# A change to a kernel

A Trainium2 kernel in raw Bass. Each change is traced through the code before it is run; then its result is given, and at the end why.

## The inputs

From the reference program:

~~~python
D_MODEL = 1024
BATCH = 1
SEQ = 1024
DEPTH = 1
N_META = 16
D_CONV = D_MODEL
CONV_WIDTH = 31
HG_HEADS = 8
HG_DK = 128
HG_DV = D_MODEL // HG_HEADS
D_HK = HG_HEADS * HG_DK
D_HV = HG_HEADS * HG_DV
CHUNK = 64
EPS = 1e-6
SPLIT_SIZES = (D_CONV, D_CONV, D_CONV, D_HK, D_HK, D_HV, D_HV, D_MODEL, D_MODEL)
D_IN = D_CONV * 3 + D_HK * 2 + D_HV * 2 + D_MODEL * 2
_first_inputs = first_inputs
_narrow_inputs = first_inputs
LEFT_CHUNKS = 8
BAND = (LEFT_CHUNKS + 1) * CHUNK
ATT_HEAD_DIM = 64
ATT_HEADS = D_MODEL // 128
ATT_WIDTH = ATT_HEADS * ATT_HEAD_DIM
REL_CLIP = 128
CONV_CH = D_MODEL // 4
CONV_K = 3
SG_WIDTH = D_MODEL // 4
SG_GROUPS = 4
SG_GROUP_DIM = SG_WIDTH // SG_GROUPS
SG_BLOCK = 128
GROUP_DIM = 64
MIX_WIDTH = ATT_WIDTH + CONV_CH + SG_WIDTH
N_GROUPS = MIX_WIDTH // GROUP_DIM
IN_WIDTH = 3 * ATT_WIDTH + 3 * CONV_CH + 2 * SG_WIDTH
D_FF = 4 * D_MODEL
_first_inputs_2 = second_inputs
_narrow_inputs_2 = second_inputs
D_MIX = D_MODEL
OFF_Q = 0
def setup_inputs(seed=0):
    out = dict(first_inputs(seed))
    for name, value in second_inputs(seed + 1).items():
        if name != "x":
            out[name + "_2"] = value
    for name, value in third_inputs(seed + 2).items():
        if name != "x":
            out[name + "_3"] = value
    return out
def setup_inputs(seed=0):
    import zlib
    import numpy as np
    out = dict(_drawn_inputs(seed))
    spreads = {}
    factors = {'rel_bias_2': 2.765}
    for name, (base, spread) in spreads.items():
        noise = np.random.default_rng([zlib.crc32(name.encode()), seed]).standard_normal(out[name].shape)
        drawn = base * np.exp(spread * noise) if base else spread * noise
        out[name] = __import__('jax').numpy.asarray(drawn.astype(out[name].dtype))
    for name, factor in factors.items():
        out[name] = (out[name] * factor).astype(out[name].dtype)
    return out
~~~

## The kernel

This version passes the check below. Parts that the changes do not touch are left out, as marked.

~~~python
from contextlib import ExitStack
import numpy as np
import concourse.bass as bass
from concourse import mybir
F = mybir.dt.float32
FR = mybir.dt.float32r
I32 = mybir.dt.int32
ACT = mybir.ActivationFunctionType
ALU = mybir.AluOpType
AX = mybir.AxisListType.X
ADD, SUB, MUL, MAX, MIN = ALU.add, ALU.subtract, ALU.mult, ALU.max, ALU.min
COPY, SQUARE, EXP, SQRT = ACT.Copy, ACT.Square, ACT.Exp, ACT.Sqrt
# ... lines 13 to 15 left out
KT = 8
META = 16
TM = T + META
TAPS = 31
HIST = TAPS - 1
EPS = 1e-6
# ... lines 22 to 26 left out
BAND = 640
# ... lines 28 to 43 left out
    CONSTS[_name] = (_n, _w)
    _n += _w
NCONST = _n
# ... lines 47 to 60 stand in the diff
DOWN_FIRST = ((0, 0), (0, 1), (0, 2), (1, 0), (1, 1), (1, 2), (0, 3), (1, 3))
class Signal:
    def __init__(self, sem, at, draft):
        self.sem, self.at, self.draft, self.n = sem, at, draft, 0
    def tick(self, *key, by=1):
        self.n += by
        assert not self.draft or key not in self.at, key
        self.at[key] = self.n
        return self.sem, by
# ... lines 70 to 80 left out
class Signals:
    def __init__(self, new):
# ... lines 83 to 86 left out
        self.hi, self.lo = new("weight_hi"), new("weight_lo")
        self.gemm, self.h_used = new("product_done"), new("tile_used")
        self.h_hi, self.h_lo_v, self.h_lo_p = new("tile_hi"), new("tile_lo_dve"), new("tile_lo_pool")
        self.ev, self.ev_v = new("evacuated_act"), new("evacuated_dve")
# ... lines 91 to 96 stand in the diff
        self.cv_pe, self.cv_act, self.cv_dve = new("conv_products"), new("conv_act"), new("conv_dve")
        self.sp_pe, self.sp_act, self.sp_dve = new("spatial_products"), new("spatial_act"), new("spatial_dve")
        self.gn_pe, self.gn_act, self.gn_dve = new("group_sums"), new("group_act"), new("group_dve")
        self.at_pe, self.at_act, self.at_dve = new("attention_products"), new("attention_act"), new("attention_dve")
        self.sc_dve = new("short_conv_dve")
        self.ml_act, self.ml_dve = new("mlp_hi"), new("mlp_dve")
# ... lines 103 to 113 left out
    def of(self, *key):
        return self.at[key]
# ... lines 116 to 127 left out
    def add(self, job):
        self.jobs.append(job)
        return job
# ... lines 131 to 136 left out
def pause(n):
    for _ in range(n):
        yield
# ... lines 140 to 145 left out
def flat(ap):
    return ap.rearrange("p a b -> p (a b)")
# ... lines 148 to 152 left out
def fp(ap):
    return ap.bitcast(F)
def program(nc, A, tables, draft):
    ctx = ExitStack()
    def new(name):
        return Signal(ctx.enter_context(nc.semaphore(name)), tables.setdefault(name, {}), draft)
# ... lines 159 to 161 left out
    raw = sb("raw", [P, 2, KT * 128])
    wh = sb("wh", [P, 2, KT * 128], FR)
    wl = sb("wl", [P, 2, KT * 128], FR)
    hh = sb("hh", [P, KT, TM], FR)
    hl = sb("hl", [P, KT, TM], FR)
    vec = sb("vec", [P, NVEC])
    cst = sb("cst", [P, NCONST])
    rr = sb("rr", [P, 2, 9])
    gmix = sb("gmix", [P, 8])
    O = X = MX = Y = B0 = sb("B0", [P, KT, T])
    psum = ctx.enter_context(nc.psum_tensor("psum", [P, 8, 512], F))
# ... lines 173 to 202 left out
    with ExitStack() as s:
# ... lines 204 to 207 left out
        bias = sb("bias", [P, 2, BAND], F, s)
# ... lines 209 to 227 left out
    with ExitStack() as s:
# ... lines 229 to 233 left out
        row = sb("row", [4, 2, T], F, s)
# ... lines 235 to 246 left out
    with ExitStack() as s:
        xc = sb("xc", [P, 8, T], F, s)
    with ExitStack() as s:
        hdh3 = sb("hdh3", [P, 4, T], FR, s)
        hdl3 = sb("hdl3", [P, 4, T], FR, s)
        t7 = sb("t7", [P, 6, T], F, s)
        R7 = sb("R7", [P, T], F, s)
        acc7 = sb("acc7", [P, T], F, s)
# ... lines 255 to 258 left out
    def V(name, i=0, n=1):
        return vec[:, VECS[name][0] + i:VECS[name][0] + i + n]
# ... lines 261 to 263 left out
    ident, ones = C("ident"), C("ones")
# ... lines 265 to 268 left out
    pairs = Banks([psum[:, 0:2, :], psum[:, 2:4, :]])
    head = Banks([psum[:, 4, :]])
    aux = Banks([psum[:, 5, :], psum[:, 6, :], psum[:, 7, :]])
    S, TL, PT, OUT = psum[:, 4:6, :], psum[:, 5, 0:128], psum[:, 6, :], psum[:, 7, :]
# ... lines 273 to 280 left out
        return c.gemm(i, 1 if i in DOWN else 0)
# ... lines 282 to 285 left out
    def side_of(ap, hf):
        return ap[:, hf * 512:(hf + 1) * 512]
    def on_pool(ver, k):
        return k in GP_TILES and (ver, k) != ("mix", 5)
# ... lines 290 to 299 left out
                sg[:, 1, 0:T], av[:, 0, 0:T])[m]
    def up_buf(tmp6, u):
        return tmp6[:, 3 + u % 3, :]
# ... lines 303 to 310 stand in the diff
        return n, 128 * (i % 8 + 1) - n
    taps = flat(psum[:, 6:8, :])
    KEEP_X = (6, 7, 4, 5, 0, 1, 2, 3)
# ... lines 314 to 318 left out
    def tensor():
        pe = nc.tensor
        side = Side()
        def grab(ring, key, until):
            x, old = ring.take(key, until)
# ... lines 324 to 331 stand in the diff
                lead = [(hd[:, 0:HEAD], 0, HEAD)]
                groups = [parts, lead] if first else [parts + lead]
            else:
                groups = [[(pr[:, j, :], off + j * 512, 512) for j in halves]]
            for g in groups:
                for n, (w, x) in enumerate(((a, xh), (b, xh), (a, xl))):
                    for out, c0, width in g:
                        ins = pe.matmul(out, w, x[:, k, c0:c0 + width], start=first and n == 0, stop=final and n == 2)
            return ins
# ... lines 341 to 347 stand in the diff
                ins = three(pr, hd, i, k, k, k == 0, k == KT - 1, hh, hl, META)
                if last and k < KT - 1:
                    ins.then_inc(*c.h_used.tick(i, k))
                if k < KT - 1:
                    side.turn()
            ins.then_inc(*c.gemm.tick(i, 0))
# ... lines 354 to 360 stand in the diff
                ins = three(pr, None, i, k, k, k == 0, k == KT - 1, hh, hl, META, (hf,))
                if k < KT - 1:
                    side.turn()
            ins.then_inc(*c.gemm.tick(i, 0))
            side.turn()
        def duo(i, ver, untils, lead=None, order=tuple(range(KT))):
            prs, hds = [None, None], [None, None]
            for e, n in duo_steps():
                k = order[n]
                if n == 0:
# ... lines 371 to 377 stand in the diff
                if n == KT - 1:
                    ins.then_inc(*c.gemm.tick(i + e, 0))
                side.turn()
        def token_sums(st, acc, off=0, meta=False):
            x = grab(aux, ("tok", st), c.root(st))
            for n in range(8):
                ins = pe.matmul(x[:, n:n + 1], acc[:, off + n * 128:off + (n + 1) * 128], ones[:, 0:1],
                                start=True, stop=True)
            if meta:
                ins = pe.matmul(x[0:META, 8:9], acc[:, 0:META], ones[:, 0:1], start=True, stop=True)
            ins.then_inc(*c.tok.tick(st))
        def spread(st, slot, meta=False):
# ... lines 390 to 410 left out
        def half_spread(st, hf, slot, x):
            for n in range(4):
                a = 4 * hf + n
                ins = pe.matmul(x[:, n * 128:(n + 1) * 128], rr[:, slot, a:a + 1].to_broadcast([P, P]), ident,
                                start=True, stop=True)
            ins.then_inc(*c.bc.tick(st, hf, slot))
# ... lines 417 to 619 left out
        def attention(j):
# ... lines 621 to 629 left out
            for n in range(19):
                m = n - 3
                if n < 16:
                    hd, i = n // 8, n % 8
                    nk, k0 = keys(n)
                    lo = 64 * hd
# ... lines 636 to 661 left out
                if 0 <= n - 2 < 16:
                    m2 = n - 2
# ... lines 664 to 718 left out
        pe.wait_ge(*c.acc_v("n5", 7))
# ... lines 720 to 722 left out
        def mlp(base, xh, xl):
            for g in range(8):
                for k in range(4):
# ... lines 726 to 741 stand in the diff
                                pe.wait_ge(*c.ml_dve("lo", base, k, 1))
                            else:
                                pe.wait_ge(*c.ml_dve("lo", base, 4 * g + k))
                        ins = three(prs[e], None, i, k, 4 * e + k, k == 0, k == 3, xh, xl, 0)
# ... lines 746 to 879 left out
        for hf in range(2):
# ... lines 881 to 883 left out
            side.add(rest("v1", hf))
        for hf in range(2):
            for u in range(4):
# ... lines 887 to 917 stand in the diff
            side.drain()
# ... lines 919 to 929 stand in the diff
        done = [0]
        def split(n):
            while done[0] <= min(n, NSLAB - 1):
                i = done[0]
                done[0] += 1
                s = i % 2
                se.wait_ge(*c.weight_in[s](i))
                if i >= 2:
                    se.wait_ge(*spent(i - 2))
                se.activation(wh[:, s, :], raw[:, s, :], COPY).then_inc(*c.hi.tick(i))
# ... lines 940 to 955 left out
        def high(ver, k, src, ready, c0=META, n=T):
# ... lines 957 to 960 left out
        def roots(st, slot, func, meta=False, **kw):
            se.wait_ge(*c.tok(st))
            x, r = aux.of("tok", st), rr[:, slot, :]
            if meta:
                se.activation(r[0:META, 8:9], x[0:META, 8:9], func, **kw)
            se.activation(r[:, 0:8], x[:, 0:8], func, **kw).then_inc(*c.root.tick(st))
        def rows(st, R, meta=False):
# ... lines 968 to 980 left out
        for k in range(KT):
            se.wait_ge(*c.loaded("x", k))
            dst = acc0[:, :] if k == 0 else sq0[:, (k - 1) % 2, :]
# ... lines 984 to 1234 left out
        se.activation(ra, ra, SQRT, bias=EPS).then_inc(*c.root.tick("o1", "sqrt"))
        se.wait_ge(*c.inv("o2", "mean"))
        se.activation(rb, rb, SQRT, bias=EPS).then_inc(*c.root.tick("o2", "sqrt"))
# ... lines 1238 to 1268 left out
        def attention(j):
# ... lines 1270 to 1274 left out
            for n in range(19):
                m = n - 3
                yield
                if 0 <= n - 2 < 16:
                    m2 = n - 2
# ... lines 1280 to 1365 left out
        for m in range(8):
# ... lines 1367 to 1373 left out
            dst = acc5[:, :] if m == 0 else t5[:, (m - 1) % 3, :]
# ... lines 1375 to 1379 left out
        def mlp(base, ver, tmp6, xh, after=None):
            for g in range(8):
                for k in range(4):
# ... lines 1383 to 1391 left out
                    elif TWICE[base] and u < 7:
                        se.wait_ge(*c.ml_dve("lo", base, 3, 1))
                    elif u >= 3:
                        se.wait_ge(*c.ml_dve("lo", base, u - 3))
                    q = up_buf(tmp6, u)
                    se.activation(q, flat(pairs.of(i, 0)), ACT.Relu).then_inc(*c.ev.tick("up", base, u))
                    se.wait_ge(*c.ml_dve("sq", base, u))
# ... lines 1399 to 1407 stand in the diff
                        after(2 * j + 1)
            if not TWICE[base]:
                split(down_at(base, 7, 3) + 2)
        def square_n6(m):
            se.wait_ge(*c.ev_v("dn", MLP2, 7, m))
            if m >= 4:
                se.wait_ge(*c.acc_v("n6", m - 3))
            dst = acc5[:, :] if m == 0 else t5[:, (6 + m) % 3, :]
# ... lines 1416 to 1482 left out
        def pooled(g):
            for j in range(2):
                se.wait_ge(*c.pl_pe(g, j))
                se.activation(Y[:, 4 + g, j * 512:(j + 1) * 512], aux.of("py", g, j), COPY,
                              scale=V("pscale", g)).then_inc(*c.ev.tick("py", g, j))
# ... lines 1488 to 1505 left out
        high("cat", 3, Y[:, 3, :], c.ms_dve("y", 3, 1))
        pooled(POOLS[3])
# ... lines 1508 to 1517 stand in the diff
            se.activation(r, r, SQRT, bias=LN_EPS).then_inc(*c.root.tick(st, hf))
# ... lines 1519 to 1555 stand in the diff
            if 4 * hf + u > 5:
                se.wait_ge(*c.ml_dve("lo", MLP3, u - 2, 0))
            se.activation(up_half(t7, u, hf), pairs.of(MLP3 + 4 * hf + u, 0)[:, hf, :],
                          ACT.Relu).then_inc(*c.ev.tick("up", MLP3, u, hf))
        def up_high(u, hf):
            se.wait_ge(*c.ml_dve("sq", MLP3, u, hf))
            se.activation(side_of(hdh3[:, u, :], hf), up_half(t7, u, hf), COPY).then_inc(*c.ml_act.tick("hi", MLP3, u, hf))
        todo = ((), (0, 1), (2, 3, 4), (5, 6, 7))
# ... lines 1564 to 1569 left out
        for u in range(4):
            split(MLP3 + 4 + u + 1)
            up_high(u, 0)
            relu_half(u, 1)
            if u:
# ... lines 1575 to 1609 stand in the diff
        def low(ver, k, src, c0=META, n=T):
            if on_pool(ver, k):
                return
            ve.wait_ge(*c.h_hi(ver, k))
            ve.tensor_tensor(hl[:, k, c0:c0 + n], src, fp(hh[:, k, c0:c0 + n]), SUB).then_inc(*c.h_lo_v.tick(ver, k))
        def inverse(st, slot, meta=False):
# ... lines 1616 to 1645 left out
        ve.tensor_tensor(lbv[:, 0, :], lbv[:, 1, :], lbv[:, 2, :], ADD).then_inc(*c.small.tick("sum"))
# ... lines 1647 to 1684 left out
        def hgrn(h):
# ... lines 1686 to 1689 left out
            def keep(lv):
                m = masks[:, lv:lv + 1, :].to_broadcast([P, 4, 128])
                for g in range(2):
                    dst, src = chunks(Ab[:, g * 512:(g + 1) * 512], 4), chunks(aux.of("A", h, lv, g), 4)
# ... lines 1694 to 1790 left out
            def add(k):
                ve.wait_ge(*c.sq("cs", k))
                if k > 1:
                    ve.wait_ge(*c.acc_v("cs", k - 1))
                ve.tensor_tensor(accc[:, :], accc[:, :], tmp[:, (23 + k) % 3, :], ADD).then_inc(*c.acc_v.tick("cs", k))
# ... lines 1796 to 1887 left out
        for n, st in enumerate(("o1", "o2")):
# ... lines 1889 to 2004 left out
                    ve.tensor_tensor(osq, oh, oh, MUL).then_inc(*c.at_dve.tick("sq", j, hd))
# ... lines 2006 to 2028 left out
        for m in range(2):
# ... lines 2030 to 2038 left out
            for n in (1, 2):
                ve.wait_ge(*c.sc_dve("tap", m, n - 1))
                key = ("tap", m, 1) if n == 1 else ("c", m)
# ... lines 2042 to 2078 left out
            ve.tensor_tensor(q, q, q, MUL).then_inc(*c.ml_dve.tick("sq", base, u, *hf))
            ve.wait_ge(*c.ml_act("hi", base, u, *hf))
            ve.tensor_tensor(xl, q, fp(xh), SUB).then_inc(*c.ml_dve.tick("lo", base, u, *hf))
        def mlp(base, tmp6, xh, xl, after=None):
            if TWICE[base]:
                for u, hf in ((0, 0), (1, 0), (0, 1), (2, 0), (1, 1), (3, 0), (2, 1), (3, 1)):
                    up(base, u, up_half(tmp6, u, hf), side_of(xh[:, u, :], hf), side_of(xl[:, u, :], hf), hf)
            for g in range(8):
                for k in range(4):
                    u = 4 * g + k
# ... lines 2089 to 2106 stand in the diff
                ve.wait_ge(*c.sq("n6", m - 1))
                if m > 2:
                    ve.wait_ge(*c.acc_v("n6", m - 2))
                ve.tensor_tensor(acc5[:, :], acc5[:, :], t5[:, (5 + m) % 3, :], ADD).then_inc(*c.acc_v.tick("n6", m - 1))
# ... lines 2111 to 2157 left out
        def mlstm(h):
# ... lines 2159 to 2204 left out
            for n in range(8):
                x, dn, hn = aux.of("h", h, n), den[:, 1, n:n + 1], h3[:, n * 128:(n + 1) * 128]
                ve.wait_ge(*c.ms_pe("h", h, n))
                ve.tensor_scalar(dn, x[:, 128:129], -1.0, None, MUL).then_inc(*c.ms_dve.tick("minus", h, n))
# ... lines 2209 to 2240 left out
        for h in range(4):
            s = h % 2
            for n, (m, dst) in enumerate(((h, q3[:, s, :]), (4 + h, k3[:, s, :]))):
# ... lines 2244 to 2250 left out
                for t in range(1, 4):
                    ve.wait_ge(*c.ms_dve("tap", h, n, t - 1))
                    key = ("tap", h, n, t) if t < 3 else ("cv", h, n)
# ... lines 2254 to 2281 left out
                ve.tensor_tensor(q[:, w:], src[:, w:], src[:, 0:T - w], ADD).then_inc(*c.pl_dve.tick("sum", g, t))
# ... lines 2283 to 2300 left out
        def add_up(st, m, hf, first):
            if m == first + 1:
                ve.tensor_tensor(side_of(sums, hf), side_of(X[:, first, :], hf), side_of(X[:, m, :], hf),
                                 ADD).then_inc(*c.acc_v.tick(st, "sum", m, hf))
            elif m > first:
                ve.wait_ge(*c.acc_v(st, "sum", m - 1, hf))
                key = (st, "sum", hf) if m == 7 else (st, "sum", m, hf)
                ve.tensor_tensor(side_of(sums, hf), side_of(sums, hf), side_of(X[:, m, :], hf),
# ... lines 2309 to 2320 stand in the diff
            ve.wait_ge(*c.tok(st, hf))
            ve.tensor_scalar(d, x[:, 0:4], 1.0 / 1024, None, MUL).then_inc(*c.inv.tick(st, hf, "mean"))
            ve.wait_ge(*c.inv(st, hf, "mean"))
            ve.tensor_tensor(r, d, d, MUL).then_inc(*c.inv.tick(st, hf, "square"))
            ve.wait_ge(*c.inv(st, hf, "square"))
            ve.scalar_tensor_tensor(r, x[:, 4:8], 1.0 / 1024, r, MUL, SUB).then_inc(*c.inv.tick(st, hf, "var"))
            ve.wait_ge(*c.root(st, hf))
            ve.reciprocal(r, r).then_inc(*c.inv.tick(st, hf))
        def half_norm(st, k, hf, g):
            x = side_of(X[:, k, :], hf)
            rows = [aux.of("row", st, hf, z) if (st, hf) != ("v2", 1) else pairs.of("row", st, hf)[:, z, :]
                    for z in range(2)]
            ve.wait_ge(*c.bc(st, hf, 0))
            ve.tensor_tensor(x, x, rows[0], SUB).then_inc(*c.nrm.tick(st, "mean", k, hf))
            ve.wait_ge(*c.nrm(st, "mean", k, hf))
            ve.wait_ge(*c.bc(st, hf, 1))
            ve.scalar_tensor_tensor(x, x, V(g, k), rows[1], MUL, MUL).then_inc(*c.nrm.tick(st, k, hf))
        def half_low(ver, k, hf):
            if on_pool(ver, k):
# ... lines 2340 to 2352 stand in the diff
        def less_mean(m):
            ve.wait_ge(*c.loaded("xc", m))
            ve.scalar_tensor_tensor(xc[:, m, :], xc[:, m, :], ALPHA, R7[:, :], MUL, SUB).then_inc(*c.nrm.tick("m1", m))
        def half_evac(m, hf):
            ve.wait_ge(*c.gemm(OUT3 + 4 * hf + m, 0))
            ve.tensor_tensor(side_of(X[:, m, :], hf), side_of(xc[:, m, :], hf), pairs.of(OUT3 + 4 * hf + m, 0)[:, hf, :],
                             ADD).then_inc(*c.ev_v.tick("x3", m, hf))
            ve.wait_ge(*c.ev_v("x3", m, hf))
            if m == 4:
                ve.wait_ge(*c.acc_v("v1", "sum", 3))
                ve.tensor_tensor(side_of(sums, hf), side_of(sums, hf), side_of(X[:, 4, :], hf),
                                 ADD).then_inc(*c.acc_v.tick("v1", "sum", 4, hf))
            else:
                add_up("v1", m, hf, 2)
        first_evac(0)
# ... lines 2368 to 2396 stand in the diff
            half_evac(m, 1)
            if m > 4:
                add_square("v1", m - 1, 1)
            for k in todo[m]:
# ... lines 2401 to 2405 left out
        half_stats("v1", 1)
        for k in range(KT):
            half_norm("v1", k, 1, "ln1_g")
            if k:
# ... lines 2410 to 2457 stand in the diff
        done = [0]
        def split(n):
            while done[0] <= min(n, NSLAB - 1):
                i = done[0]
# ... lines 2462 to 2468 stand in the diff
        def duo(i):
            split(i + 1)
# ... lines 2471 to 2474 left out
        def low(ver, k, src, c0=META, n=T):
# ... lines 2476 to 2608 left out
        def half_low(ver, k, hf):
            a = META + 512 * hf
            gp.wait_ge(*c.h_hi(ver, k, hf))
            gp.tensor_tensor(hl[:, k, a:a + 512], side_of(X[:, k, :], hf), fp(hh[:, k, a:a + 512]),
                             SUB).then_inc(*c.h_lo_p.tick(ver, k, hf))
        duo(OUT3)
# ... lines 2615 to 2633 stand in the diff
        done = [0]
        def fetch(n):
            while done[0] <= min(n, NSLAB - 1):
# ... lines 2637 to 2643 stand in the diff
            if before:
                sp.wait_ge(*before)
            sp.dma_start(out, in_).then_inc(*s.tick(*key, by=16))
        def store(key, out, in_):
# ... lines 2648 to 2779 left out
        for hf in range(2):
# ... lines 2781 to 2892 left out
    bias = I["rel_bias_2"][0][:, rel]
# ... lines 2894 to 2911 left out
def kernel(**inputs):
# ... lines 2913 to 2917 left out
    for draft in (True, False):
        nc = bacc.Bacc("TRN2", target_bir_lowering=False, num_devices=1)
        A = {n: nc.dram_tensor("in_" + n, arrays["in_" + n].shape, F, kind="ExternalInput").ap() for n in _INS}
        A["out"] = nc.dram_tensor("out_y", [KT, P, T], F, kind="ExternalOutput").ap()
# ... lines 2922 to 2925 left out
~~~

## The check

Each version is built for the chip and then run in the instruction-level simulator with its race detector on. The run must end, and the outputs must be finite and agree with the reference within bounds. A version can fail by a data race, a semaphore race, a deadlock, NaN or inf, wrong values, a read of memory that it has not written, or a refusal by the build. The simulator fills memory that was never written with NaN and refuses most reads of bytes that still belong to an earlier tile. The race detector takes semaphore waits and drains, with what follows from them, as order. Queue order serves between TensorE's matmuls and transposes, except in the row-tile case below; on another engine it does not order a compute instruction's write after an earlier compute instruction's read, whatever the distance. It also counts as data races, when nothing orders them, two engines on one PSUM bank and 32-partition quadrant, reads included; two matmuls from different row tiles of one tiling mode into one bank and quadrant; and two Pool instructions in which different Q7 cores both read or both write the same 16 partitions, the cores being counted from each operand's start partition. A wait on an engine's compute instruction covers its earlier compute instructions. Most reads of SBUF or PSUM bytes last written under another tensor's name are refused, padding included.

## Change 1, to the kernel above

~~~diff
--- before.py
+++ after.py
@@ -47,14 +47,14 @@
 HGRN, GATE, CONV, GATE_C, REC, CNV, OUT1 = 0, 24, 32, 64, 72, 80, 88
 SGU, QKV, SHORT, OUT2, MLP2 = 96, 100, 112, 118, 126
 GATES3, HEADS3, POOL3, OUT3, MLP3 = 190, 191, 207, 211, 223
-NSLAB = 295
-WEIGHTS = (list(range(219)) + list(range(215, 223)) + list(range(219, 283)) + list(range(279, 283)))
+NSLAB = 294
+WEIGHTS = (list(range(219)) + list(range(215, 223)) + list(range(219, 283)) + list(range(280, 283)))
 TWICE = {MLP2: 0, MLP3: 4}
 def up_at(base, u):
     return base + (TWICE[base] if u > 3 else 0) + 8 * (u // 4) + u % 4
 def down_at(base, g, j):
     return base + TWICE[base] + 8 * g + 4 + j
-DOWN = {down_at(m, g, j) for m in (MLP2, MLP3) for g in range(8) for j in range(4)} | set(range(NSLAB - 4, NSLAB))
+DOWN = {down_at(m, g, j) for m in (MLP2, MLP3) for g in range(8) for j in range(4)} | set(range(NSLAB - 3, NSLAB))
 BEFORE = {"rec": 71, "cnv": 79, "mrg": 87, "nx2": 95, "mix": 117, "ff2": 125, "nx3": 185, "cat": 210}
 GP_TILES = (3, 5, 7)
 DOWN_REST = tuple((e, k) for e in range(2) for k in range(4))
@@ -91,6 +91,7 @@
         self.sq, self.acc_v, self.acc_p = new("squares"), new("sums_dve"), new("sums_pool")
         self.tok, self.root, self.inv = new("token_sums"), new("token_roots"), new("token_inverses")
         self.bc, self.row, self.nrm = new("rows_spread"), new("rows_kept"), new("normed")
+        self.nrm_p = new("normed_pool")
         self.small = new("small_vectors")
         self.hg_pe, self.hg_act = new("hgrn_products"), new("hgrn_act")
         self.hg_dve, self.hg_pool = new("hgrn_dve"), new("hgrn_differences")
@@ -303,8 +304,8 @@
     def up_half(tmp6, u, hf):
         n = 4 * hf + u
         return side_of(tmp6[:, 3 + n % 6 // 2, :], n % 2)
-    def sq_half(m, hf):
-        return side_of(t7[:, m % 2, :], hf)
+    def square_of(m):
+        return t7[:, (0, 0, 1, 3, 4, 5, 0, 1)[m], :] if m else acc7[:, :]
     sums = t7[:, 2, :]
     def keys(i):
         n = min(BAND, 128 * (i % 8 + 1))
@@ -324,8 +325,12 @@
             if old:
                 pe.wait_ge(*old)
             return x
+        split_in = set()
         def three(pr, hd, i, k, kw, first, final, xh, xl, off, halves=(0, 1)):
             s = i % 2
+            if (i, kw // 4) not in split_in:
+                split_in.add((i, kw // 4))
+                pe.wait_ge(*c.lo(i, kw // 4))
             a, b = wh[:, s, kw * 128:(kw + 1) * 128], wl[:, s, kw * 128:(kw + 1) * 128]
             if hd is not None:
                 parts = [(pr[:, j, 0:REST], HEAD + j * REST, REST) for j in range(2)]
@@ -341,7 +346,6 @@
         def gemm(i, until, lead=None, ready=None, last=False):
             pr = grab(pairs, (i, 0), until)
             hd = grab(head, (i,), lead) if lead else None
-            pe.wait_ge(*c.lo(i))
             for k in range(KT):
                 if ready:
                     pe.wait_ge(*low_done(ready, k))
@@ -354,7 +358,6 @@
             side.turn()
         def gemm_half(i, hf, until, ver=None):
             pr = grab(pairs, (i, 0), until)
-            pe.wait_ge(*c.lo(i))
             for k in range(KT):
                 if ver:
                     pe.wait_ge(*low_done(ver, k, hf))
@@ -371,7 +374,6 @@
                     prs[e] = grab(pairs, (i + e, 0), untils[e])
                     if e == 0 and lead:
                         hds[0] = grab(head, (i,), lead)
-                    pe.wait_ge(*c.lo(i + e))
                 if e == 0:
                     pe.wait_ge(*low_done(ver, k))
                 ins = three(prs[e], hds[e], i + e, k, k, n == 0, n == KT - 1, hh, hl, META)
@@ -726,16 +728,12 @@
                     u = 4 * g + k
                     if u > 3 or (u > 1 and not TWICE[base]):
                         gemm(up_at(base, u), c.ev("up", base, u), last=(u == 31 and base == MLP2))
-                if g == 7 and TWICE[base]:
-                    continue
-                for j in range(4):
+                for j in range(1 if g == 7 and TWICE[base] else 4):
                     i = down_at(base, g, j)
                     prs = [None, None]
                     for e, k in DOWN_FIRST if j == 0 else DOWN_REST:
                         if k == 0:
                             prs[e] = grab(pairs, (i, e), c.ev_v("dn", base, g, 2 * j + e))
-                            if e == 0:
-                                pe.wait_ge(*c.lo(i))
                         if j == 0 and e == 0:
                             if g == 0 and TWICE[base]:
                                 pe.wait_ge(*c.ml_dve("lo", base, k, 0))
@@ -887,31 +885,22 @@
                 gemm_half(MLP3 + 4 * hf + u, hf, c.ev("up", MLP3, u, hf), "ff3" if u == 0 else None)
             side.drain()
         mlp(MLP3, hdh3, hdl3)
-        def early_mean(hf):
-            yield from pause(2 if hf else 12)
-            x = grab(aux, ("tok", "m2", hf), c.root("m2", hf))
-            pe.wait_ge(*c.acc_v("m2", hf))
-            for n in range(4):
-                a = hf * 512 + n * 128
-                ins = pe.matmul(x[:, n:n + 1], sums[:, a:a + 128], ones[:, 0:1], start=True, stop=True)
-            ins.then_inc(*c.tok.tick("m2", hf))
+        def early_mean():
+            yield from pause(5)
+            pe.wait_ge(*c.acc_v("m2"))
+            token_sums("m2", sums)
             yield from pause(2)
-            x = grab(aux, ("row", "m2", hf), c.nrm("m2", 3, hf))
-            pe.wait_ge(*c.root("m2", hf))
-            half_spread("m2", hf, 0, x)
+            pe.wait_ge(*c.root("m2"))
+            for hf in range(2):
+                half_spread("m2", hf, 0, grab(aux, ("row", "m2", hf), c.nrm("m2", 1 if hf else 7, hf)))
+        side.add(early_mean())
         for hf in range(2):
-            side.add(early_mean(hf))
-            for j in range(4):
-                i = down_at(MLP3, 7, j) + 4 * hf
-                for e, k in DOWN_FIRST if j == 0 else DOWN_REST:
+            for j in range(1, 4):
+                i = down_at(MLP3, 7, j) + 3 * hf
+                for e, k in DOWN_REST:
                     if k == 0:
                         x = grab(pairs, (i, e), c.ev_v("dn", MLP3, 7, 2 * j + e, hf))
-                        prs = [x, None] if e == 0 else [prs[0], x]
-                        if e == 0:
-                            pe.wait_ge(*c.lo(i))
-                    if j == 0 and e == 0 and hf == 0:
-                        pe.wait_ge(*c.ml_dve("lo", MLP3, 28 + k))
-                    ins = three(prs[e], None, i, k, 4 * e + k, k == 0, k == 3, hdh3, hdl3, 0, (hf,))
+                    ins = three(x, None, i, k, 4 * e + k, k == 0, k == 3, hdh3, hdl3, 0, (hf,))
                     if k == 3:
                         ins.then_inc(*c.gemm.tick(i, e))
                     side.turn()
@@ -919,11 +908,14 @@
             if hf == 0:
                 side.add(rest("v2", 0))
         half_sums("v2", 1, grab(pairs, ("tok", "v2", 1), c.inv("v2", 1, "var"))[:, 0, :])
-        x = grab(pairs, ("row", "v2", 1), c.nrm("v2", 7, 1))
+        x = grab(pairs, ("row", "v2", 1), c.nrm("v2", 5, 1))
+        y = grab(pairs, ("row for gpsimd",), c.row("v2", 1))
         pe.wait_ge(*c.inv("v2", 1, "mean"))
         half_spread("v2", 1, 0, x[:, 0, :])
         pe.wait_ge(*c.inv("v2", 1))
         half_spread("v2", 1, 1, x[:, 1, :])
+        half_spread("for gpsimd", 1, 0, y[:, 0, :])
+        half_spread("for gpsimd", 1, 1, y[:, 1, :])
     def scalar():
         se = nc.scalar
         side = Side()
@@ -1399,9 +1391,7 @@
                     if g:
                         se.wait_ge(*c.gemm(down_at(base, g - 1, 3), 1))
                     se.activation(xh[:, k, :], q, COPY).then_inc(*c.ml_act.tick("hi", base, u))
-                if g == 7 and TWICE[base]:
-                    continue
-                for j in range(4):
+                for j in range(1 if g == 7 and TWICE[base] else 4):
                     split(down_at(base, g, j) + 1)
                     if g == 7 and after:
                         after(2 * j)
@@ -1508,10 +1498,9 @@
         high("cat", 4, Y[:, 4, :], c.ev("py", 0, 1))
         def half_square(st, m, hf, ready):
             se.wait_ge(*ready)
-            if m > 2:
-                se.wait_ge(*(c.acc_p(st, m - 2, hf) if st == "v2" else c.acc_v("v1", "square", *((m - 2, hf) if m > 5 else (3,)))))
-            dst = sq_half(m, hf) if m else side_of(acc7, hf)
-            se.activation(dst, side_of(X[:, m, :], hf), SQUARE).then_inc(*c.sq.tick(st, m, hf))
+            if m > 5:
+                se.wait_ge(*(c.acc_v(st, "square", m - 5, hf) if st == "v2" else c.acc_v(st, "square", m - 5)))
+            se.activation(side_of(square_of(m), hf), side_of(X[:, m, :], hf), SQUARE).then_inc(*c.sq.tick(st, m, hf))
         def half_root(st, hf):
             r = rr[:, 1, 4 * hf:4 * hf + 4]
             se.wait_ge(*c.inv(st, hf, "var"))
@@ -1519,37 +1508,45 @@
         def half_high(k, hf):
             x, a = side_of(X[:, k, :], hf), META + 512 * hf
             se.wait_ge(*c.nrm("v1", k, hf))
-            se.activation(x, x, ACT.Identity, bias=V("ln1_b", k)).then_inc(*c.ev.tick("v1", k, hf))
-            se.wait_ge(*c.ev("v1", k, hf))
-            se.activation(hh[:, k, a:a + 512], x, COPY).then_inc(*c.h_hi.tick("ff3", k, hf))
+            if on_pool("ff3", k):
+                se.activation(x, x, ACT.Identity, bias=V("ln1_b", k)).then_inc(*c.ev.tick("v1", k, hf))
+                se.wait_ge(*c.ev("v1", k, hf))
+                se.activation(hh[:, k, a:a + 512], x, COPY).then_inc(*c.h_hi.tick("ff3", k, hf))
+            else:
+                se.activation(hh[:, k, a:a + 512], x, ACT.Identity, bias=V("ln1_b", k)).then_inc(*c.h_hi.tick("ff3", k, hf))
+        def offset(k):
+            if on_pool("ff3", k):
+                se.wait_ge(*c.ev("v1", k, 1))
+            else:
+                for hf in range(2):
+                    se.wait_ge(*c.h_lo_v("ff3", k, hf))
+                se.activation(X[:, k, :], X[:, k, :], ACT.Identity, bias=V("ln1_b", k)).then_inc(*c.ev.tick("v1", k))
         duo(OUT3)
         split(OUT3 + 3)
         roots("m1", 0, COPY, scale=1.0 / 256)
         rows("m1", R7)
         split(OUT3 + 4)
-        for k in range(3):
-            se.wait_ge(*c.nrm("m1", k))
-            dst = t7[:, k % 2, :] if k else acc7[:, :]
-            se.activation(dst, X[:, k, :], SQUARE).then_inc(*c.sq.tick("v1", k))
-        for m in range(4, 8):
+        for k, ready in ((0, c.nrm("m1", 0)), (1, c.nrm("m1", 1)), (2, c.ev_v("x3", 2))):
+            se.wait_ge(*ready)
+            se.activation(square_of(k), X[:, k, :], SQUARE).then_inc(*c.sq.tick("v1", k))
+        split(OUT3 + 5)
+        se.wait_ge(*c.ev_v("x3", 3))
+        se.activation(square_of(3), X[:, 3, :], SQUARE).then_inc(*c.sq.tick("v1", 3))
+        for m in range(5, 8):
             split(OUT3 + m + 1)
-            if m == 4:
-                se.wait_ge(*c.ev_v("x3", 3))
-                se.wait_ge(*c.acc_v("v1", "square", 1))
-                se.activation(t7[:, 1, :], X[:, 3, :], SQUARE).then_inc(*c.sq.tick("v1", 3))
-            else:
-                half_square("v1", m - 1, 0, c.ev_v("x3", m - 1, 0))
+            half_square("v1", m - 1, 0, c.ev_v("x3", m - 1, 0))
+        half_square("v1", 7, 0, c.ev_v("x3", 7, 0))
         split(OUT3 + 9)
-        half_square("v1", 7, 0, c.ev_v("x3", 7, 0))
         half_root("v1", 0)
-        todo = {5: (0, 1, 2), 6: (3, 4, 5), 7: (6, 7)}
+        todo = {5: (0, 1), 6: (2, 3, 4), 7: (5, 6)}
         for m in range(5, 8):
             split(OUT3 + m + 5)
             half_square("v1", m - 1, 1, c.ev_v("x3", m - 1, 1))
             for k in todo[m]:
                 half_high(k, 0)
+        half_square("v1", 7, 1, c.ev_v("x3", 7, 1))
         split(MLP3 + 1)
-        half_square("v1", 7, 1, c.ev_v("x3", 7, 1))
+        half_high(7, 0)
         half_root("v1", 1)
         def relu_half(u, hf):
             se.wait_ge(*c.gemm(MLP3 + 4 * hf + u, 0))
@@ -1575,35 +1572,49 @@
                 up_high(u - 1, 1)
         up_high(3, 1)
         split(MLP3 + 9)
+        for k in range(KT):
+            offset(k)
         mlp(MLP3, "ff3", t7, hdh3)
-        def early_mean(hf):
-            r, x = rr[:, 0, 4 * hf:4 * hf + 4], aux.of("tok", "m2", hf)
-            se.wait_ge(*c.tok("m2", hf))
-            se.activation(r, x[:, 0:4], COPY, scale=1.0 / 256).then_inc(*c.root.tick("m2", hf))
         def last_offset(k, hf):
             x = side_of(X[:, k, :], hf)
             se.wait_ge(*c.nrm("v2", k, hf))
             se.activation(x, x, ACT.Identity, bias=V("ln2_b", k)).then_inc(*c.ev.tick("v2", k, hf))
-        for hf in range(2):
-            i = down_at(MLP3, 7, 0) + 4 * hf
-            split(i + 1)
-            if hf:
-                half_root("v2", 0)
-            split(i + 2)
-            early_mean(hf)
-            for m in range(8):
-                if m in (0, 3):
-                    split(i + 3 + m // 3)
-                half_square("v2", m, hf, c.ev_v("dn", MLP3, 7, m, hf) if m > 3 else c.nrm("m2", m, hf))
-                if hf and m > 5:
-                    for k in (2 * m - 12, 2 * m - 11):
-                        last_offset(k, 0)
-            split(i + 5)
-        for k in range(4, 8):
+        i = down_at(MLP3, 7, 0)
+        split(i + 2)
+        roots("m2", 0, COPY, scale=1.0 / 256)
+        split(i + 3)
+        for k in (0, 1):
+            half_square("v2", k, 0, c.nrm("m2", k, 0))
+        split(i + 4)
+        half_square("v2", 2, 0, c.nrm("m2", 2, 0))
+        for m in (3, 4, 5):
+            half_square("v2", m, 0, c.ev_v("dn", MLP3, 7, m, 0))
+        split(i + 5)
+        half_square("v2", 6, 0, c.ev_v("dn", MLP3, 7, 6, 0))
+        half_square("v2", 7, 0, c.ev_v("dn", MLP3, 7, 7, 0))
+        half_root("v2", 0)
+        for k in (0, 1):
+            half_square("v2", k, 1, c.nrm("m2", k, 1))
+        split(i + 6)
+        for m in range(2, 7):
+            half_square("v2", m, 1, c.ev_v("dn", MLP3, 7, m, 1))
+            if m > 3:
+                last_offset(m - 4, 0)
+        last_offset(3, 0)
+        half_square("v2", 7, 1, c.ev_v("dn", MLP3, 7, 7, 1))
+        last_offset(4, 0)
+        half_root("v2", 1)
+        for z in range(2):
+            se.wait_ge(*c.bc("for gpsimd", 1, z))
+            se.activation(side_of(R7, z), pairs.of("row for gpsimd")[:, z, :], COPY).then_inc(*c.row.tick("v2", z))
+        for k in (5, 6, 7):
             last_offset(k, 0)
-        half_root("v2", 1)
-        for k in range(KT):
+        for k in range(6):
             last_offset(k, 1)
+        for k in (6, 7):
+            x = side_of(X[:, k, :], 1)
+            se.wait_ge(*c.nrm_p("v2", k))
+            se.activation(x, x, ACT.Identity, scale=V("ln2_g", k), bias=V("ln2_b", k)).then_inc(*c.ev.tick("v2", k, 1))
     def vector():
         ve = nc.vector
         side = Side()
@@ -2089,18 +2100,17 @@
                     if u < TWICE[base]:
                         continue
                     up(base, u, up_buf(tmp6, u), xh[:, k, :], xl[:, k, :])
-                if g == 7 and TWICE[base]:
-                    continue
-                for m in range(8):
+                for m in range(2 if g == 7 and TWICE[base] else 8):
                     i, e = down_at(base, g, m // 2), m % 2
                     ve.wait_ge(*c.gemm(i, e))
                     if g == 0 and base == MLP3:
+                        ve.wait_ge(*(c.ev("v1", m, 1) if on_pool("ff3", m) else c.ev("v1", m)))
                         ve.scalar_tensor_tensor(X[:, m, :], X[:, m, :], ALPHA, flat(pairs.of(i, e)), MUL,
                                                 ADD).then_inc(*c.ev_v.tick("dn", base, g, m))
                     else:
                         ve.tensor_tensor(X[:, m, :], X[:, m, :], flat(pairs.of(i, e)),
                                          ADD).then_inc(*c.ev_v.tick("dn", base, g, m))
-                    if g == 7:
+                    if g == 7 and after:
                         after(m)
         def add_square(m):
             if m >= 2:
@@ -2309,12 +2319,15 @@
                                  ADD).then_inc(*c.acc_v.tick(*key))
         def add_square(st, m, hf):
             ve.wait_ge(*c.sq(st, m, hf))
-            if st == "v2":
-                ve.wait_ge(*c.acc_p(st, m - 1, hf))
-            elif m > 4:
+            if m > (4 if st == "v1" else 1):
                 ve.wait_ge(*c.acc_v(st, "square", m - 1, hf))
             key = (st, hf) if m == 7 else (st, "square", m, hf)
-            ve.tensor_tensor(side_of(acc7, hf), side_of(acc7, hf), sq_half(m, hf), ADD).then_inc(*c.acc_v.tick(*key))
+            ve.tensor_tensor(side_of(acc7, hf), side_of(acc7, hf), side_of(square_of(m), hf), ADD).then_inc(*c.acc_v.tick(*key))
+        def last_value(hf):
+            ve.wait_ge(*c.acc_p("v2", 6, hf))
+            ve.wait_ge(*c.ev_v("dn", MLP3, 7, 7, hf))
+            ve.tensor_tensor(side_of(sums, hf), side_of(sums, hf), side_of(X[:, 7, :], hf),
+                             ADD).then_inc(*c.acc_v.tick("v2", "sum", hf))
         def half_stats(st, hf):
             x = aux.of("tok", st, hf) if (st, hf) != ("v2", 1) else pairs.of("tok", st, hf)[:, 0, :]
             d, r = (rr[:, z, 4 * hf:4 * hf + 4] for z in range(2))
@@ -2340,13 +2353,17 @@
                 return
             ve.wait_ge(*c.h_hi(ver, k, hf))
             a = META + 512 * hf
-            ve.tensor_tensor(hl[:, k, a:a + 512], side_of(X[:, k, :], hf), fp(hh[:, k, a:a + 512]),
-                             SUB).then_inc(*c.h_lo_v.tick(ver, k, hf))
+            ve.scalar_tensor_tensor(hl[:, k, a:a + 512], side_of(X[:, k, :], hf), V("ln1_b", k), fp(hh[:, k, a:a + 512]),
+                                    ADD, SUB).then_inc(*c.h_lo_v.tick(ver, k, hf))
         def first_evac(m):
             ve.wait_ge(*c.gemm(OUT3 + m, 0))
             ve.wait_ge(*c.loaded("xc", m))
             ve.scalar_tensor_tensor(X[:, m, :], xc[:, m, :], ALPHA, flat(pairs.of(OUT3 + m, 0)), MUL,
                                     ADD).then_inc(*c.ev_v.tick("x3", m))
+        def evac(m):
+            ve.wait_ge(*c.gemm(OUT3 + m, 0))
+            ve.wait_ge(*c.nrm("m1", m))
+            ve.tensor_tensor(X[:, m, :], xc[:, m, :], flat(pairs.of(OUT3 + m, 0)), ADD).then_inc(*c.ev_v.tick("x3", m))
         def off_mean(k):
             ve.wait_ge(*c.ev_v("x3", k))
             ve.tensor_tensor(X[:, k, :], X[:, k, :], R7[:, :], SUB).then_inc(*c.nrm.tick("m1", k))
@@ -2368,29 +2385,28 @@
         first_evac(1)
         ve.wait_ge(*c.ev_v("x3", 1))
         ve.tensor_tensor(acc7[:, :], X[:, 0, :], X[:, 1, :], ADD).then_inc(*c.acc_v.tick("m1"))
-        first_evac(2)
         ve.wait_ge(*c.row("m1", 1))
-        for k in range(3):
-            off_mean(k)
-        less_mean(3)
-        less_mean(4)
-        ve.wait_ge(*c.gemm(OUT3 + 3, 0))
-        ve.wait_ge(*c.nrm("m1", 3))
-        ve.tensor_tensor(X[:, 3, :], xc[:, 3, :], flat(pairs.of(OUT3 + 3, 0)), ADD).then_inc(*c.ev_v.tick("x3", 3))
-        for m in (5, 6, 7):
+        less_mean(2)
+        evac(2)
+        off_mean(0)
+        off_mean(1)
+        for m in range(3, 8):
             less_mean(m)
+        evac(3)
         ve.wait_ge(*c.ev_v("x3", 3))
         ve.tensor_tensor(sums, X[:, 2, :], X[:, 3, :], ADD).then_inc(*c.acc_v.tick("v1", "sum", 3))
         for k in (1, 2, 3):
             ve.wait_ge(*c.sq("v1", k))
             if k > 1:
                 ve.wait_ge(*c.acc_v("v1", "square", k - 1))
-            ve.tensor_tensor(acc7[:, :], acc7[:, :], t7[:, k % 2, :], ADD).then_inc(*c.acc_v.tick("v1", "square", k))
-            half_evac(3 + k, 0)
-        ve.wait_ge(*c.acc_v("v1", "square", 3))
-        half_evac(7, 0)
+            ve.tensor_tensor(acc7[:, :], acc7[:, :], square_of(k), ADD).then_inc(*c.acc_v.tick("v1", "square", k))
         for m in range(4, 8):
-            add_square("v1", m, 0)
+            half_evac(m, 0)
+            if m == 4:
+                ve.wait_ge(*c.acc_v("v1", "square", 3))
+            else:
+                add_square("v1", m - 1, 0)
+        add_square("v1", 7, 0)
         half_stats("v1", 0)
         todo = {4: (0, 1, 2), 5: (3, 4, 5), 6: (6, 7), 7: ()}
         for m in range(4, 8):
@@ -2410,48 +2426,89 @@
                 half_low("ff3", k - 1, 1)
         half_low("ff3", 7, 1)
         def last_sums(m, hf):
-            i, x = down_at(MLP3, 7, m // 2) + 4 * hf, side_of(X[:, m, :], hf)
+            i, x = down_at(MLP3, 7, m // 2) + 3 * hf, side_of(X[:, m, :], hf)
             ve.wait_ge(*c.gemm(i, m % 2))
-            if m > 3:
+            if m > 2 or hf:
                 ve.wait_ge(*c.nrm("m2", m, hf))
             ve.tensor_tensor(x, x, pairs.of(i, m % 2)[:, hf, :], ADD).then_inc(*c.ev_v.tick("dn", MLP3, 7, m, hf))
         def less_mean_2(k, hf):
             x = side_of(X[:, k, :], hf)
             ve.wait_ge(*c.bc("m2", hf, 0))
+            if (k, hf) == (2, 0):
+                ve.wait_ge(*c.ev_v("dn", MLP3, 7, 2, 0))
             ve.tensor_tensor(x, x, aux.of("row", "m2", hf), SUB).then_inc(*c.nrm.tick("m2", k, hf))
+        def last_rows(hf):
+            return [aux.of("row", "v2", 0, z) if hf == 0 else pairs.of("row", "v2", 1)[:, z, :] for z in range(2)]
+        def minus(k, hf):
+            x = side_of(X[:, k, :], hf)
+            ve.wait_ge(*c.bc("v2", hf, 0))
+            ve.tensor_tensor(x, x, last_rows(hf)[0], SUB).then_inc(*c.nrm.tick("v2", "mean", k, hf))
+        def times(k, hf):
+            x = side_of(X[:, k, :], hf)
+            ve.wait_ge(*c.nrm("v2", "mean", k, hf))
+            ve.wait_ge(*c.bc("v2", hf, 1))
+            ve.scalar_tensor_tensor(x, x, V("ln2_g", k), last_rows(hf)[1], MUL, MUL).then_inc(*c.nrm.tick("v2", k, hf))
         mlp(MLP3, t7, hdh3, hdl3)
-        for hf in range(2):
-            last_sums(0, hf)
-            last_sums(1, hf)
-            ve.wait_ge(*c.ev_v("dn", MLP3, 7, 1, hf))
-            ve.tensor_tensor(side_of(sums, hf), side_of(X[:, 0, :], hf), side_of(X[:, 1, :], hf),
-                             ADD).then_inc(*c.acc_v.tick("m2", hf))
-            if hf:
-                half_stats("v2", 0)
-            last_sums(2, hf)
-            last_sums(3, hf)
-            for k in (4, 5, 6, 7, 0, 1):
-                less_mean_2(k, hf)
-            last_sums(4, hf)
-            less_mean_2(2, hf)
-            less_mean_2(3, hf)
-            ve.wait_ge(*c.nrm("m2", 3, hf))
-            add_up("v2", 3, hf, 2)
-            ve.wait_ge(*c.ev_v("dn", MLP3, 7, 4, hf))
-            add_up("v2", 4, hf, 2)
-            for m in (5, 6, 7):
-                last_sums(m, hf)
-                ve.wait_ge(*c.ev_v("dn", MLP3, 7, m, hf))
-                add_up("v2", m, hf, 2)
-                if hf:
-                    half_norm("v2", 2 * m - 10, 0, "ln2_g")
-                    half_norm("v2", 2 * m - 9, 0, "ln2_g")
-            add_square("v2", 7, hf)
-        half_norm("v2", 6, 0, "ln2_g")
-        half_norm("v2", 7, 0, "ln2_g")
+        ve.wait_ge(*c.ev_v("dn", MLP3, 7, 1))
+        ve.tensor_tensor(sums, X[:, 0, :], X[:, 1, :], ADD).then_inc(*c.acc_v.tick("m2"))
+        last_sums(2, 0)
+        for k in (3, 2, 4, 0, 1, 5):
+            less_mean_2(k, 0)
+            if k == 2:
+                last_sums(3, 0)
+        last_sums(4, 0)
+        less_mean_2(6, 0)
+        less_mean_2(7, 0)
+        ve.wait_ge(*c.nrm("m2", 7, 0))
+        ve.wait_ge(*c.tok("m2"))
+        add_square("v2", 1, 0)
+        last_sums(5, 0)
+        add_square("v2", 2, 0)
+        for k in (2, 3, 4):
+            less_mean_2(k, 1)
+        last_sums(6, 0)
+        add_square("v2", 3, 0)
+        add_square("v2", 4, 0)
+        for k in (5, 6, 7):
+            less_mean_2(k, 1)
+        add_square("v2", 5, 0)
+        last_sums(7, 0)
+        last_value(0)
+        add_square("v2", 6, 0)
+        add_square("v2", 7, 0)
+        half_stats("v2", 0)
+        less_mean_2(0, 1)
+        less_mean_2(1, 1)
+        last_sums(2, 1)
+        minus(0, 0)
+        minus(1, 0)
+        add_square("v2", 1, 1)
+        last_sums(3, 1)
+        times(0, 0)
+        times(1, 0)
+        add_square("v2", 2, 1)
+        for m in (4, 5, 6):
+            last_sums(m, 1)
+            minus(m - 2, 0)
+            times(m - 2, 0)
+            add_square("v2", m - 1, 1)
+        minus(5, 0)
+        last_sums(7, 1)
+        last_value(1)
+        add_square("v2", 6, 1)
+        add_square("v2", 7, 1)
+        times(5, 0)
+        minus(6, 0)
         half_stats("v2", 1)
-        for k in range(KT):
-            half_norm("v2", k, 1, "ln2_g")
+        times(6, 0)
+        minus(7, 0)
+        times(7, 0)
+        for k in range(6):
+            minus(k, 1)
+            if k > 1:
+                times(k - 2, 1)
+        times(4, 1)
+        times(5, 1)
     def gpsimd():
         gp = nc.gpsimd
         side = Side()
@@ -2462,7 +2519,9 @@
                 done[0] += 1
                 s = i % 2
                 gp.wait_ge(*c.hi(i))
-                gp.tensor_tensor(wl[:, s, :], raw[:, s, :], fp(wh[:, s, :]), SUB).then_inc(*c.lo.tick(i))
+                for p in range(2):
+                    a = slice(p * 512, (p + 1) * 512)
+                    gp.tensor_tensor(wl[:, s, a], raw[:, s, a], fp(wh[:, s, a]), SUB).then_inc(*c.lo.tick(i, p))
         def slab(i):
             split(i + 1)
             side.turn(KT)
@@ -2615,19 +2674,40 @@
         for hf in range(2):
             split(OUT3 + 4 * hf + 11)
             half_low("ff3", 3, hf)
+            half_low("ff3", 5, hf)
             split(OUT3 + 4 * hf + 12)
-            half_low("ff3", 5, hf)
             half_low("ff3", 7, hf)
-        for hf in range(2):
-            i = down_at(MLP3, 7, 0) + 4 * hf
-            for k in range(1, 7):
-                if k in (1, 3):
-                    split(i + 3 + k // 3)
-                gp.wait_ge(*c.sq("v2", k, hf))
-                if k > 1:
-                    gp.wait_ge(*c.acc_p("v2", k - 1, hf))
-                gp.tensor_tensor(side_of(acc7, hf), side_of(acc7, hf), sq_half(k, hf),
-                                 ADD).then_inc(*c.acc_p.tick("v2", k, hf))
+        def add_value(m, hf):
+            gp.wait_ge(*c.ev_v("dn", MLP3, 7, m, hf))
+            gp.wait_ge(*c.acc_p("v2", m - 1, hf))
+            gp.tensor_tensor(side_of(sums, hf), side_of(sums, hf), side_of(X[:, m, :], hf),
+                             ADD).then_inc(*c.acc_p.tick("v2", m, hf))
+        def last_norm(k):
+            x = side_of(X[:, k, :], 1)
+            for z, op in ((0, SUB), (1, MUL)):
+                gp.wait_ge(*c.row("v2", z))
+                if z:
+                    gp.wait_ge(*c.nrm_p("mean", k))
+                gp.tensor_tensor(x, x, side_of(R7, z), op).then_inc(*c.nrm_p.tick(*(("v2", k) if z else ("mean", k))))
+        def first_values(hf):
+            gp.wait_ge(*(c.ev_v("dn", MLP3, 7, 3, hf)))
+            gp.wait_ge(*c.nrm("m2", 2, hf))
+            gp.wait_ge(*c.root("m2"))
+            gp.tensor_tensor(side_of(sums, hf), side_of(X[:, 2, :], hf), side_of(X[:, 3, :], hf),
+                             ADD).then_inc(*c.acc_p.tick("v2", 3, hf))
+        i = down_at(MLP3, 7, 0)
+        split(i + 3)
+        first_values(0)
+        add_value(4, 0)
+        split(i + 4)
+        add_value(5, 0)
+        add_value(6, 0)
+        split(i + 6)
+        first_values(1)
+        for m in (4, 5, 6):
+            add_value(m, 1)
+        last_norm(6)
+        last_norm(7)
     def sync():
         sp = nc.sync
         side = Side()
@@ -2637,7 +2717,7 @@
                 i = done[0]
                 done[0] += 1
                 if i >= 2:
-                    sp.wait_ge(*c.lo(i - 2))
+                    sp.wait_ge(*c.lo(i - 2, 1))
                 sp.dma_start(raw[:, i % 2, :], A["wts"][WEIGHTS[i]]).then_inc(*c.weight_in[i % 2].tick(i, by=16))
         def load(key, out, in_):
             s, before = c.loads.turn()
~~~

### Trace

1. The hunks, in order.
- Constants: `NSLAB` 295→294, `WEIGHTS` tail `range(280, 283)`, `DOWN` tail 3 slabs.
- New semaphore `nrm_p`.
- `square_of(m)` replaces `sq_half`: acc7 for m=0, then t7 slots 0,1,3,4,5,0,1.
- TensorE: the wait `c.lo(i, kw // 4)` moves into `three`; `mlp` runs j=0 of g=7 full width; one `early_mean`; halves for j=1..3; a third `pairs` grab, "row for gpsimd".
- ScalarE: new `half_square` waits, bias folded into `hh`, `offset`, new v2 tail, copy into `R7`.
- VectorE: bias folded into `hl`, `evac`, `last_value`, `minus`, `times`, squares summed here.
- GpSimd: `wl` split in two halves; sums values; `last_norm(6)`, `last_norm(7)`.
- Sync: waits `c.lo(i - 2, 1)`.

2. Slab counts. `WEIGHTS` has 219+8+64+3 = 294 entries. `down_at(MLP3, 7, j)` = 223+4+56+4+j = 287+j. hf=0 uses 288..290, which map to weights 280..282 (index 227 maps to 219). hf=1 uses 291..293, also 280..282. ScalarE and GpSimd both reach `split(i + 6)` = 293. The counts agree.

3. Weight buffers. `three` waits per half before the first use: down products use kw=4e+k, so e picks the half. `raw` is refetched after `c.lo(i - 2, 1)`, which covers the earlier half and, through `c.hi(i)`, the ScalarE read. `wl` is overwritten behind `c.hi(i)`, itself behind `spent(i - 2)`. The two Pool halves write disjoint columns.

4. `early_mean` timing. `DOWN_REST` has 8 steps per j, each with `side.turn()`; the body of `turn` is left out. After `pause(5)` TensorE waits `acc_v("m2")` and issues `token_sums` inside slab 288, then the spreads about two turns later. VectorE: the m2 sum, `last_sums(2, 0)` (gemm 288,0, issued earlier), `less_mean_2(3, 0)` needs `bc("m2", 0, 0)`. Does ScalarE block the root? `split(i + 2)` = 289 needs `spent(287)`, already issued, then `roots("m2")`. No cycle. The (289,0) grab waits on the evacuation of (288,0), done first; (289,1) waits `last_sums(3, 0)`, which needs only the spread.

5. `aux` ring of four. Grabs: tok m2, row m2 0, row m2 1, then those of `rest("v2", 0)`, whose body is left out. By the keys read, they are tok v2 0, row v2 0 0, row v2 0 1. These reuse the bank of row v1 1 1 (released by `nrm("v1", 7, 1)`), tok m2 (`root("m2")`) and row m2 0 (`nrm("m2", 7, 0)`, the last hf=0 reader in order 3,2,4,0,1,5,6,7). `less_mean_2(7, 0)` precedes `half_stats("v2", 0)` and `minus(0, 0)`, so the release does not depend on the new rows.

6. `rr` slot 0. `half_stats("v2", 0)` writes `rr[:, 0, 0:4]` after VectorE waited `bc("m2", 1, 0)`, which follows both m2 spreads. Ordered.

7. ScalarE split against VectorE. `split(i + 4)` = 291 waits `spent(289)`. (289,1) needs `last_sums(3, 0)`, which needs no square. `split(i + 5)` waits `spent(290)`; (290,1) needs `last_sums(5, 0)`, behind `add_square("v2", 1, 0)`; square 1 was issued before split 291. `split(i + 6)` waits `spent(291)`; (291,1) needs `last_sums(7, 0)`, behind `add_square` 5, issued before split 292. It also needs the side job not to block TensorE on anything after split 293: `half_root("v2", 0)` precedes it. `add_square("v2", 1, 1)` needs square (1,1), also earlier. No cycle in the printed waits.

8. Square buffers, v2. Slots 0 and 1 are reused at m=6,7 behind `acc_v("v2", "square", m - 5, hf)`, keys 1 and 2, both ticked. Do slots 3, 4, 5 collide with `up_buf`? Square m=3 waits `ev_v("dn", MLP3, 7, 3, 0)`, a VectorE tick later than every `lo` of g=7, and the ScalarE read of `q` precedes that `lo`. `add_square` m=1 waits `sq(1)`, covering the acc7 write of square 0.

9. Square buffers, v1. m=6 waits `acc_v("v1", "square", 1)`, m=7 key 2; the full-width readers of slots 0 and 1. Halves of hf=1 are disjoint from hf=0. acc7 is rewritten by square 0 after `nrm("m1", 0)`, which follows `row("m1", 1)` and so the m1 token sums. `add_square("v1", 4, 0)` comes after `ve.wait_ge(*c.acc_v("v1", "square", 3))`. Earlier users of slots 3..5 under t7: the first printed use is `relu_half`, later; it waits the MLP3 product, which follows the v1 normalisation and hence the sums.

10. `sums`. The m2 write follows v1 use by many waited products. `first_values` overwrites behind `root("m2")`, which follows the TensorE read, and behind `nrm("m2", 2, hf)`, later than the m2 write. X[2] for hf=1: `ev_v(…, 3, 1)` covers `last_sums(2, 1)`. For hf=0 `nrm("m2", 2, 0)` is the final write. `add_value` chains on `acc_p(m - 1)`, so Pool reads are waited. `last_value` waits `acc_p("v2", 6, hf)`. `minus(k, 0)` overwrites X behind `bc("v2", 0, 0)`, downstream of sums and squares.

11. `less_mean_2` on X[0], X[1]: the earlier VectorE read in the m2 sum is ordered through `bc("m2")`. X[3..7] were last written at g=6, covered by the wait `ev_v("dn", MLP3, 7, 1)`. `last_sums(2, 0)` adds before the mean is removed, guarded by the (2,0) special wait; addition commutes. Value sums run over tiles 2..7 as before, scale 1/256 unchanged.

12. Folded bias. `hh` = X+b, `hl` = (X+b)−hh, with the same `ln1_b`; VectorE reads X after `h_hi`, which follows `nrm`. `offset(k)` writes X after both `h_lo_v`, which follow the ScalarE read. The g=0 evacuation waits `ev("v1", m)` or `ev("v1", m, 1)`. For Pool tiles the Pool read of X precedes the up products that this evacuation depends on.

13. Tail PSUM. With two pairs, tok v2 1 and row v2 1 take both; `y` reuses the tok pair and waits `inv("v2", 1, "var")` before the x spreads. `half_stats("v2", 1)` needs only the token sums and, later, `root`; `half_root("v2", 1)` precedes the R7 copy. ScalarE reads y bank z after `bc("for gpsimd", 1, z)`; bank 0 is read while TensorE writes bank 1. The Trainium skill, "PSUM — Partial Sum Buffer", places collisions per bank and quadrant, so this is clean. VectorE reads only the x pair by then.

14. `R7` and `last_norm`. The key `row("v2", 1)` is ticked by the copy z=1; any other tick of that key would sit in `rows`, left out, and no printed call uses "v2". The R7 write follows its v1 readers transitively. Pool touches SBUF only, each core on its own partitions; `row("v2", 0)` descends from the v2 sums, so X[6], X[7] are final, and the multiply waits `nrm_p("mean", k)`. Both cores-by-partition patterns start at partition 0. ScalarE applies gain and bias, ticking the `ev("v2", k, 1)` key kept for the stores.

15. Weighing. No printed step leads to a race, cycle or changed value. The riskiest new access is the y pair overwriting the token sums, closed by the grab's wait on `c.inv("v2", 1, "var")`; next is the side job timing of steps 5 and 7, partly unseen. The forecast is a pass.

Verdict before the run: it passes the check (chance of passing: 77 in 100).

### Result

The version passed the check. It also gave the right result on a Trainium2 chip.

## Why change 1 passed

A near version failed with a data race:

~~~text
PsumBankConflict: PSUM bank conflict (core 0): DVE READ(psum) and the earlier Activation READ(psum) both use PSUM bank 0, partitions 0-31, and nothing orders them: the earlier instruction is Activation instruction #1254 and engine DVE is only synchronized with Activation instructions through #1253.
Prior Instruction I-21500 : ACT Activation wait:S[rows_spread]>=26 out=[dt.float32@R7_set:[[1024, 128], [1, 512]]] in=[dt.float32@psum_set:[[4096, 128], [1, 512]], 0, 1, 0] func=ActivationFunctionType.Copy  update:S[rows_kept]++1
[cut]
~~~

From that version to this one:

~~~diff
--- before.py
+++ after.py
@@ -910,8 +910,11 @@
         half_sums("v2", 1, grab(pairs, ("tok", "v2", 1), c.inv("v2", 1, "var"))[:, 0, :])
         x = grab(pairs, ("row", "v2", 1), c.nrm("v2", 5, 1))
+        y = grab(pairs, ("row for gpsimd",), c.row("v2", 1))
         pe.wait_ge(*c.inv("v2", 1, "mean"))
         half_spread("v2", 1, 0, x[:, 0, :])
         pe.wait_ge(*c.inv("v2", 1))
         half_spread("v2", 1, 1, x[:, 1, :])
+        half_spread("for gpsimd", 1, 0, y[:, 0, :])
+        half_spread("for gpsimd", 1, 1, y[:, 1, :])
     def scalar():
         se = nc.scalar
@@ -1603,6 +1606,6 @@
         half_root("v2", 1)
         for z in range(2):
-            se.wait_ge(*c.bc("v2", 1, z))
-            se.activation(side_of(R7, z), pairs.of("row", "v2", 1)[:, z, :], COPY).then_inc(*c.row.tick("v2", z))
+            se.wait_ge(*c.bc("for gpsimd", 1, z))
+            se.activation(side_of(R7, z), pairs.of("row for gpsimd")[:, z, :], COPY).then_inc(*c.row.tick("v2", z))
         for k in (5, 6, 7):
             last_offset(k, 0)
~~~

The weakest place is the tail, where ScalarE copies the mean and inverse rows into `R7` for `last_norm` while VectorE reads the same rows from PSUM in `minus(k, 1)` and `times(k, 1)`. The deciding rule is in the message and in the Trainium skill, "PSUM — Partial Sum Buffer": two engines on one bank and quadrant collide, read against read included.

In the near version the copy read `pairs.of("row", "v2", 1)[:, z, :]` after `c.bc("v2", 1, z)`. `minus(k, 1)` waits only on `c.bc("v2", hf, 0)`, so nothing ordered the two readers. The message shows this: I-21500 waits on `rows_spread`, copies PSUM bank 0 into `R7`, and conflicts with a DVE read, likely `minus(0, 1)`; the message does not name it.

This version gives ScalarE its own banks: `y = grab(pairs, ("row for gpsimd",), c.row("v2", 1))`, filled by two more `half_spread` calls. With two pairs, `y` takes the pair of the token sums. Its grab waits `c.inv("v2", 1, "var")`, VectorE's last read there, so of the two pairs VectorE afterwards reads only `x`; its other PSUM reads, in `times(6, 0)`, `minus(7, 0)` and `times(7, 0)`, are of `aux` banks. The copy of bank z waits `c.bc("for gpsimd", 1, z)`, so within that pair it can overlap only TensorE's write to the other bank. The near version on a chip: not run.

The trace in hindsight. Step 13 decided it: it placed `y` in the token-sum pair behind `c.inv("v2", 1, "var")` and noted that VectorE then reads only the `x` pair, the separation the near version lacked. It did not say that the separate pair exists to keep two readers apart. Step 15 named the overwrite of the token sums as the main risk rather than the read against read.

One sentence of step 13 is false as written: VectorE does not read only the `x` pair by then, since `times(6, 0)`, `minus(7, 0)` and `times(7, 0)` follow `half_stats("v2", 1)` and read the `aux` rows. Those are banks 4 and 7, apart from `y`, so the conclusion stands.

Steps 4, 5, 7, 9 and 14 rested on left-out lines: `turn`, `rest`, `spent`, earlier users of t7's bytes, `rows`. The pass settles them for the checker: no cycle from the side jobs, no race on the `aux` ring.

To carry over. When a change adds a second engine as reader of a PSUM result, check that the two readers use different banks or quadrants, or that a semaphore orders them. A shared wait on the producing matmul orders neither reader against the other.
